# A change to a kernel

A Trainium2 kernel in Tile. Each change is traced through the code before it is run; then its result is given, and at the end why.

## The inputs

From the reference program:

~~~python
D_MODEL = 1024
BATCH = 1
SEQ = 1024
DEPTH = 1
PLE_DIM = 256
BRANCH_WIDTH = D_MODEL // 2
N_BRANCH = 3
FOX_HEAD_DIM = 64
FOX_HEADS = BRANCH_WIDTH // FOX_HEAD_DIM
FOX_WIDTH = FOX_HEADS * FOX_HEAD_DIM
FOX_BLOCK = 128
SC_WIDTH = BRANCH_WIDTH
SC_KERNEL = 3
DN_HEAD_DIM = 128
DN_HEADS = BRANCH_WIDTH // DN_HEAD_DIM
DN_WIDTH = DN_HEADS * DN_HEAD_DIM
DN_CONV = 4
DN_CHUNK = 64
D_FF = 128 * ((8 * D_MODEL // 3 + 127) // 128)
FFN_CONV = 3
EPS = 1e-6
IN_SIZES = (3 * FOX_WIDTH, FOX_HEADS, 3 * SC_WIDTH, 3 * DN_WIDTH, DN_HEADS, DN_HEADS, DN_WIDTH, N_BRANCH * D_MODEL)
IN_WIDTH = sum(IN_SIZES)
kernel_name = 'hybrid_fox_shortconv_gdn_parallel_block'
~~~

The reference program's inputs, by name, type and shape:

~~~text
x: float32 [1, 1024, 1024]
p: float32 [1, 1, 1024, 256]
g_mix: float32 [1, 1024]
w_in: float32 [1, 1024, 8208]
b_fox_f: float32 [1, 8]
fox_q_gain: float32 [1, 64]
fox_k_gain: float32 [1, 64]
sc_conv_w: float32 [1, 3, 512]
dn_conv_w: float32 [1, 4, 1536]
dn_a_log: float32 [1, 4]
dn_dt_bias: float32 [1, 4]
dn_norm_gain: float32 [1, 128]
w_branch: float32 [1, 3, 512, 1024]
w_o: float32 [1, 1024, 1024]
g_ffn: float32 [1, 1024]
w_up: float32 [1, 1024, 5632]
ffn_conv_w: float32 [1, 3, 5632]
w_down: float32 [1, 2816, 1024]
g_ple: float32 [1, 1024]
w_ple_gate: float32 [1, 1024, 1024]
w_ple: float32 [1, 256, 1024]
~~~

## The kernel

This version passes the check below. Parts that the changes do not touch are left out, as marked.

~~~python
from contextlib import ExitStack, contextmanager
import concourse.bass as bass
import concourse.tile as tile
from concourse import mybir
from concourse._compat import with_exitstack
F32 = mybir.dt.float32
F32R = mybir.dt.float32r
AF = mybir.ActivationFunctionType
ALU = mybir.AluOpType
AX = mybir.AxisListType
P = 128
T = 1024
D = 1024
KT = D // P
NF = 22
EPS = 1e-6
BIG = 1e30
LOG2E = 1.4426950408889634
LN2_HI, LN2_LO = 0.693145751953125, 1.4286068203094172e-6
ROUND = 1.5 * 2**23
# ... lines 21 to 26 stand in the diff
        "fox": [["", "", "", "s"],
                ["k", "gs", "", ""],
                ["", "", "", ""],
                ["", "v", "", ""],
                ["ks", "", "k", "k"],
                ["", "", "g", ""],
                ["", "", "", "s"],
                ["v", "s", "g", ""]]}
NB = (slice(0, 512), slice(512, 1024))
C_G1, C_G2, C_G3, C_QG, C_KG, C_SC, C_DN, C_NG, C_FF = 0, 8, 16, 24, 25, 26, 38, 86, 87
NCOL = C_FF + 132
U_FQ, U_FK, U_FV, U_SB, U_SC, U_SV, U_DN, U_Z, U_GT = 0, 4, 8, 12, 16, 20, 24, 36, 40
@with_exitstack
def hybrid_block(ctx: ExitStack, tc: tile.TileContext, I, out, dbg=None):
    nc = tc.nc
    dbg = dbg or {}
    V, S, G, Q = nc.vector, nc.scalar, nc.gpsimd, nc.sync
    uid = [0]
    def nm(s):
        uid[0] += 1
        return f"{s}_{uid[0]}"
    cp = ctx.enter_context(tc.tile_pool(name="cp", bufs=1))
    wp = ctx.enter_context(tc.tile_pool(name="wp", bufs=2))
    xp = ctx.enter_context(tc.tile_pool(name="xp", bufs=16))
    dr = ctx.enter_context(tc.tile_pool(name="dr", bufs=1, space=bass.MemoryType.DRAM))
    scopes, homes = [], {}
    @contextmanager
    def phase(name, psum=None, **roles):
        with ExitStack() as es:
            def pool(n, **k):
                return es.enter_context(tc.tile_pool(name=n, bufs=1, reuse_waits="tile", **k))
            sb = pool(name)
            ps = pool(name + "p", space=bass.MemoryType.PSUM) if psum else None
            old = dict(homes)
            homes.update({r: (sb, n) for r, n in roles.items()})
            homes.update({r: (ps, n) for r, n in (psum or {}).items()})
            scopes.append(sb)
            yield
            scopes.pop()
            homes.clear()
            homes.update(old)
    def pt(tag, bufs, w=512, dt=F32):
        pool, n = homes.setdefault(tag, (scopes[-1], bufs))
        return pool.tile([P, w], dt, tag=tag, name=nm(tag), bufs=n)
    def bank(role):
        pool, n = homes[role]
        return pool.tile([P, 512], F32, tag=role, name=nm(role), bufs=n)
    def mmb():
        return bank("mm")
    def smb():
        return bank("sm")
    def evb():
        return bank("ev")
    def tmp(role="tmp", dt=F32, w=512):
        return pt(role if role in homes else "tmp", 0, 516, dt)[:, 0:w]
    def small(n):
        return cp.tile([P, 8], F32, tag="small", name=nm("small"), bufs=24)[:, 0:n]
    def const(shape, dt, name):
        return cp.tile(shape, dt, tag=name, name=name)
    S.preload_act_table_set("natural_log_exp_and_others")
    cst = const([P, 7, P], F32, "cst")
    cols = const([P, NCOL], F32, "cols")
    rows = const([P, 16], F32, "rows")
    Q.dma_start(cols, I["cols"])
    ident, Uf, maskI, maskS, caus, bdf, off32 = (cst[:, i, :] for i in range(7))
    ones_r = const([P, P], F32R, "ones_r")
# ... lines 93 to 114 stand in the diff
            for j in range(kts):
                h, l = mov[j]
                wh, wl = w[(koff + j) // 4]
                sl = slice((koff + j) % 4 * P, (koff + j) % 4 * P + P)
                mm(ps, wh[:, sl], h[:, NB[nb]], j == 0, False)
# ... lines 120 to 125 stand in the diff
        if t is None:
            t = tmp("t") if w == 512 else small(w)
        S.activation(t, ps, AF.Ln, scale=scale)
        S.activation(y, t, AF.Exp, scale=-0.5)
        S.activation(t, y, AF.Square)
        V.scalar_tensor_tensor(out=t, in0=t, scalar=(0.5 if neg else -0.5) * scale, in1=ps, op0=ALU.mult, op1=ALU.mult)
        return t, y
    def newton(o, t, y, neg=False):
        V.scalar_tensor_tensor(out=o, in0=t, scalar=-1.5 if neg else 1.5, in1=y, op0=ALU.add, op1=ALU.mult)
    def norm_operand(kt, x, c):
        h, l = (xp.tile([P, T], F32R, tag="xg", name=nm("xg")) for _ in range(2))
        for nb in range(2):
            S.activation(h[:, NB[nb]], x[:, NB[nb]], AF.Copy, scale=col(c + kt))
            V.scalar_tensor_tensor(out=l[:, NB[nb]], in0=x[:, NB[nb]], scalar=col(c + kt),
                                   in1=h.bitcast(F32)[:, NB[nb]], op0=ALU.mult, op1=ALU.subtract)
        return h, l
    def sumsq(acc, x, first, eng=(G, G)):
        for nb in range(2):
            if first:
                S.activation(acc[nb], x[:, NB[nb]], AF.Square)
            else:
                sq = tmp("sq")
                S.activation(sq, x[:, NB[nb]], AF.Square)
                eng[nb].tensor_tensor(out=acc[nb], in0=acc[nb], in1=sq, op=ALU.add)
    def make_rstd(acc):
        r = cp.tile([P, T], F32, tag="rs", name=nm("rs"))
        for nb in range(2):
            h, l = tmp("h", F32R), tmp("l", F32R)
            S.activation(h, acc[nb], AF.Copy)
            V.scalar_tensor_tensor(out=l, in0=acc[nb], scalar=D * EPS / P, in1=h.bitcast(F32),
                                   op0=ALU.add, op1=ALU.subtract)
            ps = smb()
            mm(ps, ones_r, h, True, False)
            mm(ps, ones_r, l, False, True)
            newton(r[:, NB[nb]], *rsqrt(ps, 1.0 / D))
        return r
    ydr = [[dr.tile([P, T], F32, tag=f"y{b}{j}", name=f"y{b}{j}") for j in range(4)] for b in range(3)]
    ydn = dr.tile([P, 4, T], F32, tag="ydn", name="ydn")
    qdr = dr.tile([P, 4, T], F32, tag="qdr", name="qdr")
    kdr = dr.tile([P, 4, T], F32, tag="kdr", name="kdr")
# ... lines 166 to 171 stand in the diff
                                          ("beta", "eG", "eGt", "kdx", "nbe", "ssqq"))
    bd_r = const([P, P], F32R, "bd_r")
    U_r = const([P, P], F32R, "U_r")
    early = {}
    def first_norm():
        ones_f = pt("ones_f", 1, P)
        V.memset(ones_f, 1.0)
        V.tensor_copy(ones_r, ones_f)
        wsr, wsp = pt("wsr", 1, P), pt("wsp", 1, 256, F32R)
        pair = wsp.rearrange("p (k t c) -> p k t c", t=2, c=16)
        Q.dma_start(wsr, I["wsm"])
        S.activation(pair[:, :, 0], wsr.rearrange("p (k c) -> p k c", c=16), AF.Copy)
        V.tensor_tensor(out=pair[:, :, 1], in0=wsr.rearrange("p (k c) -> p k c", c=16),
                        in1=pair[:, :, 0].bitcast(F32), op=ALU.subtract)
        acc = [pt("acc", 2) for _ in range(2)]
        xr, xg = [pt("xr", 8, T) for _ in range(KT)], []
        for kt in range(KT):
            Q.dma_start(xr[kt], I["xT"][kt])
            xg.append(norm_operand(kt, xr[kt], C_G1))
            if kt == 1:
                early[U_FQ] = wload(I["win"][U_FQ])
        Q.dma_start(cst, I["cst"])
        Q.dma_start(rows, I["rows"])
# ... lines 195 to 197 left out
        for nb in range(2):
            for kt in range(KT):
                h, l = xg[kt]
                for n, x in ((32, h), (16, l)) if kt == 0 else ((16, l), (32, h)):
                    mm(few[nb][:n], wsp[:, kt * 32 : kt * 32 + n], x[:, NB[nb]], kt == 0 and n == 32,
                       kt == KT - 1 and n == 32)
        for kt in range(KT):
            sumsq(acc, xr[kt], kt == 0, (V, G))
        return xg, make_rstd(acc), few
    def exp32(x):
        n, r, k = (pt(t, 1, x.shape[-1]) for t in ("en", "er", "Yz"))
        k = k.bitcast(mybir.dt.int32)
        V.tensor_scalar(out=x, in0=x, scalar1=87.0, scalar2=-87.0, op0=ALU.min, op1=ALU.max)
        V.tensor_scalar(out=n, in0=x, scalar1=LOG2E, scalar2=ROUND, op0=ALU.mult, op1=ALU.add)
        V.tensor_scalar(out=n, in0=n, scalar1=-ROUND, scalar2=None, op0=ALU.add)
        V.tensor_scalar(out=k, in0=n, scalar1=127.0, scalar2=None, op0=ALU.add)
        V.tensor_scalar(out=k, in0=k, scalar1=23, scalar2=None, op0=ALU.logical_shift_left)
        V.scalar_tensor_tensor(out=r, in0=n, scalar=-LN2_HI, in1=x, op0=ALU.mult, op1=ALU.add)
        V.scalar_tensor_tensor(out=r, in0=n, scalar=-LN2_LO, in1=r, op0=ALU.mult, op1=ALU.add)
        V.tensor_scalar(out=x, in0=r, scalar1=1.0 / 5040, scalar2=None, op0=ALU.mult)
        for c in (720, 120, 24, 6, 2, 1):
            V.scalar_tensor_tensor(out=x, in0=x, scalar=1.0 / c, in1=r, op0=ALU.add, op1=ALU.mult)
        V.scalar_tensor_tensor(out=x, in0=x, scalar=1.0, in1=k.bitcast(F32), op0=ALU.add, op1=ALU.mult)
    def few_logits(few):
        sm32 = pt("sm32", 1, T)
        for nb, ps in enumerate(few):
            V.tensor_tensor(out=sm32[:32, NB[nb]], in0=ps[:32], in1=rs[:32, NB[nb]], op=ALU.mult)
# ... lines 225 to 230 left out
        V.tensor_tensor(out=smt, in0=smt, in1=both[:, :, 1], op=ALU.add)
        return smt
    def scalars(smt):
# ... lines 234 to 241 left out
        V.scalar_tensor_tensor(out=Y[:, :, 0:8], in0=smt[:, :, 0:8], scalar=-1.0,
                               in1=rows[:, 0:8].unsqueeze(1).to_broadcast([P, 8, 8]),
                               op0=ALU.mult, op1=ALU.subtract)
        V.tensor_tensor(out=Y[:, :, 8:12], in0=smt[:, :, 12:16],
                        in1=rows[:, 8:12].unsqueeze(1).to_broadcast([P, 8, 4]), op=ALU.add)
        V.scalar_tensor_tensor(out=Ye, in0=Y, scalar=-1.0, in1=Y, op0=ALU.mult, op1=ALU.min)
# ... lines 248 to 251 left out
        V.tensor_scalar(out=z, in0=e, scalar1=2.0, scalar2=None, op0=ALU.add)
        V.reciprocal(z, z)
        V.scalar_tensor_tensor(out=z, in0=z, scalar=2.0, in1=e, op0=ALU.mult, op1=ALU.mult)
        V.scalar_tensor_tensor(out=q, in0=z, scalar=0.25, in1=z, op0=ALU.mult, op1=ALU.mult)
        V.tensor_scalar(out=a, in0=q, scalar1=1.0 / 17, scalar2=None, op0=ALU.mult)
        for c in (15, 13, 11, 9, 7, 5, 3):
            V.scalar_tensor_tensor(out=a, in0=a, scalar=1.0 / c, in1=q, op0=ALU.add, op1=ALU.mult)
        V.scalar_tensor_tensor(out=a, in0=a, scalar=1.0, in1=z, op0=ALU.add, op1=ALU.mult)
        V.scalar_tensor_tensor(out=y[:, 0:96], in0=y[:, 0:96], scalar=0.0, in1=a, op0=ALU.max, op1=ALU.add)
        lf = flat("er")
        V.tensor_scalar(out=byc(lf)[:, 0:8, :], in0=Y[:, :, 0:8].rearrange("p t c -> p c t"), scalar1=-1.0,
                        scalar2=None, op0=ALU.mult)
        V.scalar_tensor_tensor(out=byc(lf)[:, 8:12, :], in0=Y[:, :, 8:12].rearrange("p t c -> p c t"), scalar=-1.0,
                               in1=ye[:, 96:100].unsqueeze(2).to_broadcast([P, 4, 8]), op0=ALU.mult, op1=ALU.mult)
        lfh, lfl = (pt(n, 1, 96, F32R) for n in ("lfh", "lfl"))
        split(lfh, lfl, lf[:, 0:96])
        V.tensor_scalar(out=beta, in0=smt[:, :, 8:12].rearrange("p t c -> p c t"), scalar1=-80.0, scalar2=None,
                        op0=ALU.max)
        S.activation(beta, beta, AF.Exp, scale=-1.0)
        S.activation(beta, beta, AF.Ln, bias=1.0)
        S.activation(beta, beta, AF.Exp, scale=-1.0)
        ptot, pg = smb(), smb()
        for m, o in ((ones_r, ptot), (U_r, pg)):
            mm(o[:, 0:96], m, lfh, True, False)
            mm(o[:, 0:96], m, lfl, False, True)
# ... lines 277 to 279 left out
        for t in range(7):
            V.tensor_tensor(out=cpre[:, 0:8, t + 1], in0=cpre[:, 0:8, t], in1=tot[:, 0:8, t], op=ALU.add)
        V.tensor_tensor(out=gall, in0=pg[:, 0:96].rearrange("p (c t) -> p c t", t=8), in1=cpre, op=ALU.add)
# ... lines 283 to 286 left out
        Q.dma_start(cdr.rearrange("c (t i) -> (c t) i", i=P), gt[:96])
        S.activation(eG, Gc, AF.Exp)
        S.activation(eGt, tot[:, 8:12, :], AF.Exp)
        V.tensor_tensor(out=kdx, in0=tot[:, 8:12, :], in1=Gc, op=ALU.subtract)
        S.activation(kdx, kdx, AF.Exp)
        V.scalar_tensor_tensor(out=nbe, in0=eG, scalar=-1.0, in1=beta, op0=ALU.mult, op1=ALU.mult)
    def sq_sum(x, m, eps, q):
        h, l = tmp("h", F32R), tmp("l", F32R)
        S.activation(h, x, AF.Square)
        G.tensor_tensor(out=q, in0=x, in1=x, op=ALU.mult)
        V.scalar_tensor_tensor(out=l, in0=q, scalar=eps, in1=h.bitcast(F32), op0=ALU.add, op1=ALU.subtract)
        ps = evb()
        mm(ps, m, h, True, False)
        mm(ps, m, l, False, True)
        return ps
    def conv_in(nb, prev, k):
        cv = tmp("cv", w=516)
        if nb == 0:
            G.memset(cv[:, 0 : k - 1], 0.0)
        else:
            G.tensor_copy(cv[:, 0 : k - 1], prev[:, 512 : 512 + k - 1])
        return cv
    def conv_out(cv, c0, k):
        o = tmp("o")
        S.activation(o, cv[:, 0:512], AF.Copy, scale=col(c0))
        for i in range(1, k):
            V.scalar_tensor_tensor(out=o, in0=cv[:, i : i + 512], scalar=col(c0 + i), in1=o,
                                   op0=ALU.mult, op1=ALU.add)
        return o
    def short_conv(j):
        hold = {}
        def ev_sc(nb, ps):
            t = pt("sc", 3)
            V.tensor_tensor(out=t, in0=ps, in1=rs[:, NB[nb]], op=ALU.mult)
            hold["c", nb] = t
        def ev_sv(nb, ps):
            cv = conv_in(nb, hold.get(("cv", 0)), 3)
            hold["cv", nb] = cv
            t = cv[:, 2:514]
            V.tensor_tensor(out=t, in0=ps, in1=rs[:, NB[nb]], op=ALU.mult)
            G.tensor_tensor(out=t, in0=t, in1=hold["c", nb], op=ALU.mult)
            o = conv_out(cv, C_SC + 3 * j, 3)
            y = hold["c", nb]
            G.tensor_tensor(out=y, in0=o, in1=rs[:, NB[nb]], op=ALU.mult)
            hold["y", nb] = y
        def ev_sb(nb, ps):
            y = hold["y", nb]
            V.tensor_tensor(out=y, in0=ps, in1=y, op=ALU.mult)
            Q.dma_start(ydr[1][j][:, NB[nb]], y)
        def run(kind):
            u, f = {"c": (U_SC, ev_sc), "v": (U_SV, ev_sv), "b": (U_SB, ev_sb)}[kind]
            dense(wload(I["win"][u + j]), KT, xg, f)
        return run
    def fox_proj(j):
        def st():
            return pt("st", 10, T, F32R)
        qs, kh, kl, vs = [], [], [], []
        def evac_qk(isq):
            def f(nb, ps):
                s = NB[nb]
                u = tmp("o")
                V.tensor_tensor(out=u, in0=ps, in1=rs[:, s], op=ALU.mult)
                q = tmp("sg")
                t, y = rsqrt(sq_sum(u, bd_r, EPS, q), 1.0 if isq else 1.0 / 64, neg=isq, t=q)
                G.tensor_tensor(out=u, in0=u, in1=y, op=ALU.mult)
                newton(u, t, u, neg=isq)
                g = col(C_QG if isq else C_KG)
                def low(o, i, hi):
                    V.scalar_tensor_tensor(out=o, in0=u[i], scalar=g[i], in1=hi.bitcast(F32)[i, s],
                                           op0=ALU.mult, op1=ALU.subtract)
                for e in range(2):
                    a, b = slice(64 * e, 64 * e + 64), slice(64 - 64 * e, 128 - 64 * e)
                    if isq:
                        S.activation(qs[e][a, s], u[a], AF.Copy, scale=g[a])
                        low(qs[e][b, s], a, qs[e])
                    else:
                        S.activation(kh[e][a, s], u[a], AF.Copy, scale=g[a])
                        S.activation(kh[e][b, s], u[a], AF.Copy, scale=g[a])
                        low(kl[e][a, s], a, kh[e])
                        S.activation(kl[e][b, s], kl[e].bitcast(F32)[a, s], AF.Copy)
# ... lines 367 to 390 left out
        for nb in range(2):
# ... lines 392 to 394 left out
    def softmax(e, b, cb, cd, qs, kh, kl, vs):
        pr = []
        for s in range(2):
            qt = 2 * b + s
            n = (qt + 1) * P
            sp, mn, sm = [], small(4), small(4)
# ... lines 401 to 432 left out
    def weigh(j, e, b, pr, vs):
        a, b_ = slice(64 * e, 64 * e + 64), slice(64 - 64 * e, 128 - 64 * e)
        py = bank("py")
        def values(i, w, h, l):
            last = i == b
# ... lines 438 to 460 left out
        V.tensor_tensor(out=yt[a, 0:256], in0=py[a, 0:256], in1=yt[a, 256:512], op=ALU.add)
# ... lines 462 to 473 left out
    gdr = {}
    def sigmoid(o):
        sg = tmp("sg")
        V.tensor_scalar(out=sg, in0=o, scalar1=-80.0, scalar2=None, op0=ALU.max)
        S.activation(sg, sg, AF.Exp, scale=-1.0)
        S.activation(sg, sg, AF.Ln, bias=1.0)
        S.activation(sg, sg, AF.Exp, scale=-1.0)
        return sg
    def silu(o):
        sg = sigmoid(o)
        G.tensor_tensor(out=o, in0=o, in1=sg, op=ALU.mult)
        return sg
    def gate_tile(b, dt):
# ... lines 487 to 490 left out
        gdr[b, dt] = dr.tile([P, T], F32, tag=f"g{b}{dt}", name=f"g{b}{dt}")
# ... lines 492 to 499 left out
    def dn_tile(kind, h):
        hold = {}
        ki = "qkv".index(kind)
        def f(nb, ps):
            cv = conv_in(nb, hold.get(0), 4)
# ... lines 505 to 507 left out
            sg = silu(o)
# ... lines 509 to 520 left out
        S.activation(e, e, AF.Exp, scale=sign)
        return gb, e
    def dn_solve():
        A, TT = (pt(n, 1, 4096).rearrange("p (x j) -> p x j", j=P) for n in ("A", "TT"))
        G.memset(TT, 0.0)
        for c in range(8):
            _, ee = decay(c, maskS, ALU.max, -1.0)
# ... lines 528 to 537 left out
        for b in range(4):
            p = slice(32 * b, 32 * b + 32)
# ... lines 540 to 543 left out
        for r in range(1, 32):
# ... lines 545 to 547 left out
            V.tensor_reduce(out=TL[:, r, 0:r], in_=pv, axis=AX.X, op=ALU.add, negate=True)
        for b in range(4):
            p = slice(32 * b, 32 * b + 32)
            V.transpose(out=TT[p, :, p].rearrange("p x c -> p c x"), in_=TL[p].rearrange("p r c -> p c r"))
        Ac, Tc = ([x[:, 4 * c : 4 * c + 4, :] for c in range(8)] for x in (A, TT))
        Xs, ws, w2s = [], {}, {}
        def to64(c):
            Xt = pt("X", 8)
            G.memset(Xt, 0.0)
            for b in range(4):
                p = slice(32 * b, 32 * b + 32)
                V.transpose(out=chunk(Xt)[p, :, p], in_=Tc[c][p, :, p])
            Xs.append(Xt)
            A1 = pt("A1", 1)
            G.tensor_tensor(out=chunk(A1), in0=Ac[c], in1=cbc(off32), op=ALU.mult)
            pw = smb()
            for h in range(4):
                mm(pw[:, hs(h)], A1[:, hs(h)], Xt[:, hs(h)], True, True)
            ws[c] = pt("sw", 2)
            S.activation(ws[c], pw, AF.Copy)
        def add64(c):
            px, pt_ = smb(), smb()
            for h in range(4):
                mm(px[:, hs(h)], Tc[c][:, h, :], ws[c][:, hs(h)], True, True)
            for h in range(4):
                mm(pt_[:, hs(h)], ws[c][:, hs(h)], Tc[c][:, h, :], True, True)
            V.tensor_tensor(out=Xs[c], in0=Xs[c], in1=px, op=ALU.subtract)
            V.tensor_tensor(out=Tc[c], in0=Tc[c], in1=chunk(pt_), op=ALU.subtract)
        def to128(c):
            p2 = smb()
            for h in range(4):
                mm(p2[0:64, h * 64 : h * 64 + 64], Ac[c][64:128, h, 0:64], chunk(Xs[c])[64:128, h, 64:128], True, True)
            w2s[c] = pt("w2", 2, 256)
            S.activation(w2s[c][0:64], p2[0:64, 0:256], AF.Copy)
        def add128(c):
            p3 = smb()
            for h in range(4):
                f = slice(h * 64, h * 64 + 64)
                mm(p3[0:64, f], Tc[c][0:64, h, 0:64], w2s[c][0:64, f], True, True)
            S.activation(chunk(Xs[c])[0:64, :, 64:128], p3[0:64, 0:256].rearrange("p (h c) -> p h c", c=64),
                         AF.Copy, scale=-1.0)
        for k in range(11):
            for i, f in enumerate((to64, add64, to128, add128)):
# ... lines 591 to 593 left out
    def dn_prep(c):
        kc, qc, vc = pt("ks", 2), pt("qc", 2), pt("vc", 2)
        for t, d in ((kc, kdr), (qc, qdr), (vc, vdr)):
            Q.dma_start(chunk(t), d[:, :, hs(c)])
        kdt, bv, pd, qe = (pt(t, 2) for t in ("kdt", "bv", "pd", "qe"))
# ... lines 599 to 601 left out
        V.tensor_tensor(out=chunk(kdt), in0=chunk(pk_), in1=bc(kdx, c), op=ALU.mult)
# ... lines 603 to 605 left out
        V.tensor_tensor(out=chunk(bv), in0=chunk(pv_), in1=bc(beta, c), op=ALU.mult)
        S.activation(qe, qc, AF.Square)
        pq_ = evb()
        for h in range(4):
            mm(pq_[:, h : h + 1], qe[:, hs(h)], Uf[:, 127:128], True, True)
# ... lines 611 to 613 left out
        G.tensor_tensor(out=qe, in0=qe, in1=qc, op=ALU.mult)
        ps = evb()
        for h in range(4):
            mm(ps[:, hs(h)], kc[:, hs(h)], qc[:, hs(h)], True, True)
        V.tensor_tensor(out=pd, in0=ps, in1=et, op=ALU.mult)
        return kc, kdt, bv, pd, qe
    def dn_state(c, Sst, X, kc, kdt, bv, pd, qe):
        w = bv
        if c:
            w = pt("w", 1)
            pa = smb()
            for h in range(4):
                mm(pa[:, hs(h)], kc[:, hs(h)], Sst[:, hs(h)], True, True)
            for h in range(4):
                V.scalar_tensor_tensor(out=w[:, hs(h)], in0=pa[:, hs(h)], scalar=nbe[:, h, c : c + 1],
                                       in1=bv[:, hs(h)], op0=ALU.mult, op1=ALU.add)
        pvn = smb()
        for h in range(4):
            mm(pvn[:, hs(h)], X[:, hs(h)], w[:, hs(h)], True, True)
        vn = pt("vn", 2)
        S.activation(vn, pvn, AF.Copy)
# ... lines 635 to 637 left out
        for h in range(4):
            mm(pst_[:, hs(h)], kdt[:, hs(h)], vn[:, hs(h)], True, True)
# ... lines 640 to 642 left out
        else:
            for h in range(4):
                V.scalar_tensor_tensor(out=Sn[:, hs(h)], in0=Sst[:, hs(h)], scalar=eGt[:, h, c : c + 1],
                                       in1=pst_[:, hs(h)], op0=ALU.mult, op1=ALU.add)
        return vn, Sn
    def dn_out(c, Sst, vn, pd, qe):
        po = bank("po")
        for h in range(4):
            if c:
                mm(po[:, hs(h)], qe[:, hs(h)], Sst[:, hs(h)], True, False)
            mm(po[:, hs(h)], pd[:, hs(h)], vn[:, hs(h)], c == 0, True)
        so, s2, ro = small(4), small(4), small(4)
        for h in range(4):
            S.activation(dump(), po[:, hs(h)], AF.Square, accum_out=so[:, h : h + 1])
        V.tensor_scalar(out=s2, in0=ssq_q[:, :, c], scalar1=EPS, scalar2=P * EPS, op0=ALU.add, op1=ALU.mult)
        V.scalar_tensor_tensor(out=so, in0=so, scalar=1.0 / P, in1=s2, op0=ALU.mult, op1=ALU.add)
        newton(ro, *rsqrt(so, 1.0))
        o = pt("on", 1)
        V.tensor_tensor(out=chunk(o), in0=chunk(po), in1=ro.unsqueeze(2).to_broadcast(eb), op=ALU.mult)
# ... lines 662 to 665 left out
        S.activation(yo, pot, AF.Copy, scale=col(C_NG))
        Q.dma_start(ydn[:, :, hs(c)], chunk(yo))
# ... lines 668 to 673 left out
    def mark():
        marks.append(pe[0].ins)
    def filler(kinds, back=LAG):
        for k in kinds:
            if spare.get(k):
                with tc.issue_after(marks[max(0, len(marks) - 1 - back)]):
                    spare[k].pop(0)()
    with phase("fx", psum=dict(mm=MM, ev=1), cv=3, o=3, sg=2, h=1, l=1, y=1, sc=3,
               smt=1, Y=1, ye=1, en=1, er=1, Yz=1, Yq=1, lfh=1, lfl=1):
        with phase("f0", psum=dict(sm=4), tmp=8):
            xg, rs, few = first_norm()
            smt = few_logits(few)
        with phase("f1", psum=dict(sm=SM1, py=1, pq=PQ)):
# ... lines 687 to 693 left out
            for j in range(4):
                for e in range(2):
                    hd = attention_head(j, e)
                    for b in range(4):
# ... lines 698 to 703 left out
                        if j < 3 and e == 0 and b == 3:
                            proj.append(fox_proj(j + 1))
# ... lines 706 to 710 left out
        with phase("f2", psum=dict(sm=SM2, po=1), X=8, et=2):
            filler("kkkk")
            mark()
            with phase("f2s"):
# ... lines 715 to 718 left out
            with phase("f2t"):
                preps = [dn_prep(0), dn_prep(1)]
                Ss, vns = [None], []
                for c in range(9):
                    if c < 8:
                        vn, Sn = dn_state(c, Ss[c], Xs[c], *preps[c])
                        vns.append(vn)
                        Ss.append(Sn)
                        mark()
                    if c:
                        dn_out(c - 1, Ss[c - 1], vns[c - 1], *preps[c - 1][3:])
                    if 2 <= c + 1 < 8:
                        preps.append(dn_prep(c + 1))
# ... lines 732 to 871 stand in the diff
            for j in range(4):
                Q.dma_start(o[j], ydn[:, j, :] if b == 2 else ydr[b][j])
def layout(inputs):
    import numpy as np
    a = {k: np.asarray(v) for k, v in inputs.items()}
    f32 = np.float32
    def units(w, kt):
        m = w.shape[1] // P
        return np.ascontiguousarray(w.reshape(kt, P, m, P).transpose(2, 1, 0, 3).reshape(m, P, kt * P))
    w_in = a["w_in"][0]
    big = [w_in[:, 0:1536], w_in[:, 1544:3080], w_in[:, 3080:4616], w_in[:, 4624:8208]]
    small = np.concatenate([w_in[:, 1536:1544], w_in[:, 4616:4624]], axis=1)
    o = {}
    o["xT"] = np.ascontiguousarray(a["x"][0].T.reshape(KT, P, T))
    o["pT"] = np.ascontiguousarray(a["p"][0, 0].T.reshape(2, P, T))
    o["win"] = np.concatenate([units(w, KT) for w in big], axis=0)
    o["wsm"] = np.ascontiguousarray(small.reshape(KT, P, 16).transpose(1, 0, 2).reshape(P, KT * 16))
    wb = a["w_branch"][0].reshape(3, 4, P, 4, 2, P)
    o["wbr"] = np.ascontiguousarray(wb.transpose(0, 3, 2, 4, 1, 5).reshape(12, P, 1024))
    o["wo"] = units(a["w_o"][0], KT)
    o["wup"] = units(a["w_up"][0], KT)
    wd = a["w_down"][0].reshape(NF, P, 4, 2, P)
    o["wdn"] = np.ascontiguousarray(np.concatenate(
        [wd[f0:f1].transpose(1, 2, 3, 0, 4).reshape(P, -1) for f0, f1 in GROUPS], axis=1))
    o["wpg"] = units(a["w_ple_gate"][0], KT)
    wp = a["w_ple"][0].reshape(2, P, 2, 4, P)
    o["wple"] = np.ascontiguousarray(wp.transpose(2, 1, 3, 0, 4).reshape(2, P, 1024))
    def cols(v):
        return v.reshape(-1, P).T
    def taps(w):
        k, c = w.shape
        return w.reshape(k, c // P, P).transpose(2, 1, 0).reshape(P, -1)
    o["cols"] = np.ascontiguousarray(np.concatenate([
        cols(a["g_mix"][0]), cols(a["g_ffn"][0]), cols(a["g_ple"][0]),
        cols(np.concatenate([a["fox_q_gain"][0]] * 2)), cols(np.concatenate([a["fox_k_gain"][0]] * 2)),
        taps(a["sc_conv_w"][0]), taps(a["dn_conv_w"][0]), cols(a["dn_norm_gain"][0]), taps(a["ffn_conv_w"][0]),
    ], axis=1))
    row = np.concatenate([a["b_fox_f"][0], a["dn_dt_bias"][0], a["dn_a_log"][0]])
    o["rows"] = np.ascontiguousarray(np.broadcast_to(row, (P, 16)))
    i, j = np.arange(P)[:, None], np.arange(P)[None, :]
    z = f32(0)
    o["cst"] = np.stack([
        (i == j).astype(f32), (i <= j).astype(f32),
        np.where(j >= i, f32(BIG), f32(-BIG)), np.where(j < i, f32(-BIG), f32(BIG)), np.where(j <= i, z, f32(BIG)),
        (i // 64 == j // 64).astype(f32),
        ((i // 64 == j // 64) & (i // 32 == j // 32 + 1)).astype(f32),
    ], axis=1).astype(f32)
    return o
def kernel(**inputs):
    import numpy as np
# ... lines 922 to 928 stand in the diff
        hybrid_block(tc, I, out)
    r = run_bass_kernel_spmd(nc, [arrays], core_ids=[0])
    got = np.asarray(r.results[0]["outT"])
    return np.ascontiguousarray(got.reshape(D, T).T).reshape(1, T, D)
~~~

## The check

Each version is built for the chip and then run in the instruction-level simulator with its race detector on. The run must end, and the outputs must be finite and agree with the reference within bounds. A version can fail by a data race, a semaphore race, a deadlock, NaN or inf, wrong values, a read of memory that it has not written, or a refusal by the build. The simulator fills memory that was never written with NaN and refuses most reads of bytes that still belong to an earlier tile. Tile gives a tile its slot at its first write; tiles of one tag take their slots in the order in which the code first writes them, while other ready work may be reordered; a deadlock over slots is found when the kernel is built. The race detector takes semaphore waits and drains, with what follows from them, as order. Queue order serves between TensorE's matmuls and transposes, except in the row-tile case below; on another engine it does not order a compute instruction's write after an earlier compute instruction's read, whatever the distance. It also counts as data races, when nothing orders them, two engines on one PSUM bank and 32-partition quadrant, reads included; two matmuls from different row tiles of one tiling mode into one bank and quadrant; and two Pool instructions in which different Q7 cores both read or both write the same 16 partitions, the cores being counted from each operand's start partition. A wait on an engine's compute instruction covers its earlier compute instructions. Most reads of SBUF or PSUM bytes last written under another tensor's name are refused, padding included.

## Change 1, to the kernel above

~~~diff
--- before.py
+++ after.py
@@ -21,6 +21,8 @@
 GROUPS = [(0, 4), (4, 8), (8, 12), (12, 16), (16, 19), (19, 22)]
 TC_ARGS = dict(schedule_with_timeline_sim=True)
 LAG, NDVE, WPOOL = 5, 1, 1
+WR, WO, SUMS, SUBS = 2, 5, "gvgv", "vvvvvvg"
+PLAIN = 2
 MM, PQ, SM1, SM2 = 2, 2, 2, 4
 PLAN = {"start": "kgs", "tail": "", "solve": "zzzzzvvvv",
         "steps": ["zs", "sz", "zs", "s", "s", "ks", "g", "sgs", "gs"],
@@ -93,22 +95,25 @@
     def col(i):
         return cols[:, i : i + 1]
     pe = [None]
-    def mm(o, l, r, start, stop):
-        pe[0] = nc.tensor.matmul(o, lhsT=l, rhs=r, start=start, stop=stop)
+    def mm(o, l, r, start, stop, more=False):
+        pe[0] = nc.tensor.matmul(o, lhsT=l, rhs=r, start=start, stop=stop, skip_group_check=more)
     def split(h, l, x, eng=None):
         S.activation(h, x, AF.Copy)
         (eng or V).tensor_tensor(out=l, in0=x, in1=h.bitcast(F32), op=ALU.subtract)
     weng = [G if WPOOL else V]
+    def wraw(src, n=1024):
+        wr = wp.tile([P, 1024], F32, tag="wr", name=nm("wr"), bufs=WR)
+        Q.dma_start(wr[:, :n], src)
+        return wr
+    def wsplit(x, eng):
+        m = x.shape[-1]
+        w = wp.tile([P, 1024], F32R, tag="wo", name=nm("wo"), bufs=WO)
+        h, l = w[:, 0:m], w[:, 512 : 512 + m]
+        split(h, l, x, eng)
+        return h, l
     def wload(src, n=1024, eng=None):
-        wr = wp.tile([P, 1024], F32, tag="wr", name=nm("wr"), bufs=2)
-        Q.dma_start(wr[:, :n], src)
-        parts = []
-        for c in range(0, n, 512):
-            m = min(512, n - c)
-            h, l = (wp.tile([P, 512], F32R, tag=t, name=nm(t), bufs=3) for t in ("wh", "wl"))
-            split(h[:, :m], l[:, :m], wr[:, c : c + m], eng or weng[0])
-            parts.append((h, l))
-        return parts
+        wr = wraw(src, n)
+        return [wsplit(wr[:, c : min(c + 512, n)], eng or weng[0]) for c in range(0, n, 512)]
     def dense(w, kts, mov, evac, koff=0):
         for nb in range(2):
             ps = mmb()
@@ -120,6 +125,79 @@
                 mm(ps, wh[:, sl], l[:, NB[nb]], False, False)
                 mm(ps, wl[:, sl], h[:, NB[nb]], False, j == kts - 1)
             evac(nb, ps)
+    def product(ps, w, xs, more=False):
+        wh, wl = w
+        for j, x in enumerate(xs):
+            sl = slice(j * P, j * P + P)
+            h, l = x[:, 0:512], x[:, 512:1024]
+            mm(ps, wh[:, sl], h, j == 0 and not more, False, more)
+            mm(ps, wh[:, sl], l, False, False, more)
+            mm(ps, wl[:, sl], h, False, j == len(xs) - 1, more)
+    def operand(x, new):
+        o = new()
+        split(o[:, 0:512], o[:, 512:1024], x)
+        return o
+    def moving_sums(b1, b2, new, eng):
+        x11, x12, x21, x22 = b1[:, NB[0]], b1[:, NB[1]], b2[:, NB[0]], b2[:, NB[1]]
+        t3, t2 = pt("u", 4), pt("u", 4)
+        for e, o, x, y in zip(eng, (t3, x12, t2, x21), (x22, x12, x22, x21), (x12, x11, x12, t2)):
+            (G if e == "g" else V).tensor_tensor(out=o, in0=x, in1=y, op=ALU.subtract)
+        return {6: operand(t2, new), 5: operand(x12, new), 7: operand(t3, new), 4: operand(x21, new)}
+    def wpair(src, n=1024):
+        w = pt("wq", 3, 1024)
+        Q.dma_start(w[:, :n], src)
+        return w
+    def stationary(a, b, m):
+        a11, a12, a21, a22 = a[:, 0:m], a[:, m : 2 * m], b[:, 0:m], b[:, m : 2 * m]
+        s1, s2, s3, s4 = (pt("ws", 3)[:, 0:m] for _ in range(4))
+        for e, o, x, y, op in zip(SUMS, (s1, s2, s3, s4), (a21, s1, a11, a12), (a22, a11, a21, s2), (ALU.add,) + (ALU.subtract,) * 3):
+            (G if e == "g" else V).tensor_tensor(out=o, in0=x, in1=y, op=op)
+        return {k: lambda x=x, e=e: wsplit(x, G if e == "g" else V)
+                for k, x, e in zip((1, 4, 2, 6, 3, 7, 5), (a11, a22, a12, s2, s4, s3, s1), SUBS)}
+    def seven(pairs, xs):
+        old = None
+        for new in [*pairs, None]:
+            if new:
+                w, (c11, c12, c21, c22), done = new()
+                a, b, c = mmb(), mmb(), mmb()
+                s1, u2, v = pt("u", 4), pt("u", 4), pt("u", 4)
+                product(a, w[1](), xs[1])
+                S.activation(s1, a, AF.Copy)
+            if old:
+                oa, ob, ou2, ow, o12, o21, odone = old
+                product(oa, ow[3](), xs[3], True)
+                S.activation(o12, oa, AF.Copy)
+            if new:
+                product(c, w[2](), xs[2])
+                V.tensor_tensor(out=c11, in0=c, in1=s1, op=ALU.add)
+            if old:
+                product(ob, ow[4](), xs[4], True)
+                V.tensor_tensor(out=o21, in0=ob, in1=ou2, op=ALU.add)
+                odone()
+            if new:
+                product(a, w[6](), xs[6], True)
+                S.activation(u2, a, AF.Copy)
+                product(b, w[7](), xs[7])
+                product(a, w[5](), xs[5], True)
+                S.activation(v, a, AF.Copy)
+                V.tensor_tensor(out=c22, in0=b, in1=v, op=ALU.add)
+                old = a, b, u2, w, c12, c21, done
+    def plain(ws, xs, outs):
+        ps = [mmb() for _ in range(4)]
+        ws = [w() for w in ws]
+        for k in range(8):
+            kt, half = k // 2, k % 2
+            for m in range(2):
+                wh, wl = ws[2 * m + half]
+                sl = slice(kt * P, kt * P + P)
+                for nb in range(2):
+                    x = xs[half, nb][kt]
+                    h, l, o = x[:, 0:512], x[:, 512:1024], ps[2 * m + nb]
+                    mm(o, wh[:, sl], h, k == 0, False)
+                    mm(o, wh[:, sl], l, False, False)
+                    mm(o, wl[:, sl], h, False, k == 7)
+        for o, p in zip(outs, ps):
+            S.activation(o, p, AF.Copy)
     def rsqrt(ps, scale, neg=False, t=None):
         w = ps.shape[-1]
         y = tmp("y") if w == 512 else small(w)
@@ -166,6 +244,8 @@
     zdr = dr.tile([P, 4, T], F32, tag="zdr", name="zdr")
     cdr = dr.tile([12, T], F32, tag="cdr", name="cdr")
     vdr = dr.tile([P, 4, T], F32, tag="vdr", name="vdr")
+    x2dr, pdr = ([dr.tile([P, T], F32, tag=f"{n}{k}", name=f"{n}{k}") for k in range(8)] for n in ("x2d", "pd"))
+    adr = [dr.tile([P, T], F32, tag=f"ad{f}", name=f"ad{f}") for f in range(NF)]
     gall = const([P, 12, 8], F32, "gall")
     Gc = gall[:, 8:12, :]
     beta, eG, eGt, kdx, nbe, ssq_q = (const([P, 4, 8], F32, n) for n in
@@ -732,140 +812,173 @@
                     filler(PLAN["steps"][c], 1)
                 filler("zzzz" + "s" * 12, 0)
     weng[0] = V
+    def xgt():
+        return xp.tile([P, T], F32R, tag="xg", name=nm("xg"))
     def big(dt=F32):
-        return pt("a", 19, T, dt)
-    with phase("me", psum=dict(mm=4, sm=2), tmp=10):
-        merged = [big() for _ in range(8)]
-        mh = []
-        for bi, b in enumerate((1, 0, 2)):
-            ys = []
-            for j in range(4):
-                yr, h, l = big(), big(F32R), big(F32R)
-                Q.dma_start(yr, ydr[b][j] if b < 2 else ydn[:, j, :])
-                if b == 2:
-                    zr = big()
-                    Q.dma_start(zr, zdr[:, j, :])
-                    G.tensor_tensor(out=yr, in0=yr, in1=zr, op=ALU.mult)
-                split(h, l, yr)
-                ys.append((h, l))
-            for d2 in range(4):
-                sgs = {}
-                for dt in (2 * d2, 2 * d2 + 1):
+        return pt("a", 16, T, dt)
+    with phase("la", psum=dict(mm=6, sm=2), a=16):
+        with phase("me", tmp=9, sg=4, yr=6):
+            def yr():
+                return pt("yr", 6, T)
+            for b in (1, 0, 2):
+                for dt in range(8):
                     if (b, dt) in gdr:
+                        continue
+                    gdr[b, dt] = dr.tile([P, T], F32, tag=f"g{b}{dt}", name=f"g{b}{dt}")
+                    def ev_g(nb, ps, b=b, dt=dt):
+                        g = tmp()
+                        V.tensor_tensor(out=g, in0=ps, in1=rs[:, NB[nb]], op=ALU.mult)
+                        S.activation(g, g, AF.Sigmoid)
+                        Q.dma_start(gdr[b, dt][:, NB[nb]], g)
+                    dense(wload(I["win"][U_GT + 8 * b + dt]), KT, xg, ev_g)
+            merged = [big() for _ in range(8)]
+            for bi, b in enumerate((1, 0, 2)):
+                ys = []
+                for j in range(4):
+                    y, h, l = yr(), xgt(), xgt()
+                    Q.dma_start(y, ydr[b][j] if b < 2 else ydn[:, j, :])
+                    if b == 2:
+                        zr = yr()
+                        Q.dma_start(zr, zdr[:, j, :])
+                        G.tensor_tensor(out=y, in0=y, in1=zr, op=ALU.mult)
+                    split(h, l, y)
+                    ys.append((h, l))
+                for d2 in range(4):
+                    sgs = {}
+                    for dt in (2 * d2, 2 * d2 + 1):
                         for nb in range(2):
                             sgs[dt, nb] = pt("sg", 4)
                             Q.dma_start(sgs[dt, nb], gdr[b, dt][:, NB[nb]])
-                        continue
-                    def ev_g(nb, ps, dt=dt):
-                        sg = pt("sg", 4)
-                        V.tensor_tensor(out=sg, in0=ps, in1=rs[:, NB[nb]], op=ALU.mult)
-                        S.activation(sg, sg, AF.Sigmoid)
-                        sgs[dt, nb] = sg
-                    dense(wload(I["win"][U_GT + 8 * b + dt]), KT, xg, ev_g)
-                w = wload(I["wbr"][4 * b + d2])
-                for dt in (2 * d2, 2 * d2 + 1):
-                    def ev_b(nb, ps, dt=dt):
-                        m = merged[dt][:, NB[nb]]
-                        if bi == 0:
-                            V.tensor_tensor(out=m, in0=ps, in1=sgs[dt, nb], op=ALU.mult)
-                            return
-                        t = sgs[dt, nb]
-                        V.tensor_tensor(out=t, in0=ps, in1=t, op=ALU.mult)
-                        G.tensor_tensor(out=m, in0=m, in1=t, op=ALU.add)
-                    dense(w, 4, ys, ev_b, koff=4 * (dt % 2))
-        for dt in range(8):
-            h = xp.tile([P, T], F32R, tag="xg", name=nm("xg"))
-            l = big(F32R)
-            for nb in range(2):
-                split(h[:, NB[nb]], l[:, NB[nb]], merged[dt][:, NB[nb]])
-            mh.append((h, l))
-        x2 = [big() for _ in range(8)]
-        acc = [tmp() for _ in range(2)]
-        xg2 = []
-        for dt in range(8):
-            Q.dma_start(x2[dt], I["xT"][dt])
-            def ev_o(nb, ps, dt=dt):
-                V.tensor_tensor(out=x2[dt][:, NB[nb]], in0=ps, in1=x2[dt][:, NB[nb]], op=ALU.add)
-            dense(wload(I["wo"][dt]), KT, mh, ev_o)
-            sumsq(acc, x2[dt], dt == 0)
-            xg2.append(norm_operand(dt, x2[dt], C_G2))
-        rs2 = make_rstd(acc)
-        acts = {}
-        def up(f):
-            hold = {}
-            def evac(half):
-                def g(nb, ps):
-                    cv = conv_in(nb, hold.get((half, 0)), 3)
-                    hold[half, nb] = cv
-                    V.tensor_tensor(out=cv[:, 2:514], in0=ps, in1=rs2[:, NB[nb]], op=ALU.mult)
-                    o = conv_out(cv, C_FF + 3 * (half * NF + f), 3)
-                    if half == 0:
-                        sg = pt("sg", 4)
-                        S.activation(sg, o, AF.Sigmoid)
-                        G.tensor_tensor(out=sg, in0=o, in1=sg, op=ALU.mult)
-                        hold["a", nb] = sg
-                    else:
-                        if nb == 0:
-                            acts[f] = big(F32R), big(F32R)
-                        V.tensor_tensor(out=o, in0=o, in1=hold["a", nb], op=ALU.mult)
-                        h, l = acts[f]
-                        split(h[:, NB[nb]], l[:, NB[nb]], o)
-                return g
-            dense(wload(I["wup"][f]), KT, xg2, evac(0))
-            dense(wload(I["wup"][NF + f]), KT, xg2, evac(1))
-        def down(f0, f1):
-            n = f1 - f0
-            for d2 in range(4):
-                c0 = f0 * 1024 + d2 * 256 * n
-                w = wload(I["wdn"][:, c0 : c0 + 256 * n], 256 * n)
-                for dt in (2 * d2, 2 * d2 + 1):
-                    def ev(nb, ps, dt=dt):
-                        V.tensor_tensor(out=x2[dt][:, NB[nb]], in0=ps, in1=x2[dt][:, NB[nb]], op=ALU.add)
-                    dense(w, n, [acts[f] for f in range(f0, f1)], ev, koff=n * (dt % 2))
-        for f0, f1 in GROUPS:
-            for f in range(f0, f1):
-                up(f)
-            down(f0, f1)
-        acc = [tmp() for _ in range(2)]
-        xg3 = []
-        for dt in range(8):
-            sumsq(acc, x2[dt], dt == 0)
-            xg3.append(norm_operand(dt, x2[dt], C_G3))
-        rs3 = make_rstd(acc)
-        ph = []
-        for k in range(2):
-            pr_, h, l = big(), big(F32R), big(F32R)
-            Q.dma_start(pr_, I["pT"][k])
-            split(h, l, pr_)
-            ph.append((h, l))
-        for dt in range(8):
-            if dt % 4 == 0:
-                wple = wload(I["wple"][dt // 4])
-            last = dt == 7
-            parts = {}
-            def finish(nb, g, other):
-                V.tensor_tensor(out=g, in0=other, in1=g, op=ALU.mult)
-                V.tensor_tensor(out=g, in0=g, in1=x2[dt][:, NB[nb]], op=ALU.add)
-                Q.dma_start(out[dt][:, NB[nb]], g)
-            def ev_p(nb, ps):
-                if last:
-                    return finish(nb, parts[nb], ps)
-                parts[nb] = pt("sg", 4)
-                S.activation(parts[nb], ps, AF.Copy)
-            def ev_f(nb, ps, dt=dt):
-                g = tmp()
-                V.tensor_tensor(out=g, in0=ps, in1=rs3[:, NB[nb]], op=ALU.mult)
-                S.activation(g, g, AF.Sigmoid)
-                if last:
-                    parts[nb] = g
-                else:
-                    finish(nb, g, parts[nb])
-            def ple():
+                    w = wload(I["wbr"][4 * b + d2])
+                    for dt in (2 * d2, 2 * d2 + 1):
+                        def ev_b(nb, ps, dt=dt):
+                            m = merged[dt][:, NB[nb]]
+                            if bi == 0:
+                                V.tensor_tensor(out=m, in0=ps, in1=sgs[dt, nb], op=ALU.mult)
+                                return
+                            t = sgs[dt, nb]
+                            V.tensor_tensor(out=t, in0=ps, in1=t, op=ALU.mult)
+                            G.tensor_tensor(out=m, in0=m, in1=t, op=ALU.add)
+                        dense(w, 4, ys, ev_b, koff=4 * (dt % 2))
+            mh = []
+            for dt in range(8):
+                h, l = big(F32R), xgt()
+                for nb in range(2):
+                    split(h[:, NB[nb]], l[:, NB[nb]], merged[dt][:, NB[nb]])
+                mh.append((h, l))
+            acc = [tmp() for _ in range(2)]
+            x2s = []
+            for dt in range(8):
+                x2 = big()
+                Q.dma_start(x2, I["xT"][dt])
+                def ev_o(nb, ps):
+                    V.tensor_tensor(out=x2[:, NB[nb]], in0=ps, in1=x2[:, NB[nb]], op=ALU.add)
+                dense(wload(I["wo"][dt]), KT, mh, ev_o)
+                sumsq(acc, x2, dt == 0, (V, G))
+                Q.dma_start(x2dr[dt], x2)
+                x2s.append(x2)
+            rs2 = make_rstd(acc)
+            ph = []
+            for k in range(2):
+                pr_, h, l = yr(), pt("yr", 6, T, F32R), pt("yr", 6, T, F32R)
+                Q.dma_start(pr_, I["pT"][k])
+                split(h, l, pr_)
+                ph.append((h, l))
+            for dt in range(8):
+                if dt % 4 == 0:
+                    wple = wload(I["wple"][dt // 4])
+                def ev_p(nb, ps, dt=dt):
+                    t = tmp()
+                    S.activation(t, ps, AF.Copy)
+                    Q.dma_start(pdr[dt][:, NB[nb]], t)
                 dense(wple, 2, ph, ev_p, koff=2 * (dt % 4))
-            def gate():
+        with phase("up"):
+            def taps(cv, c0):
+                o = pt("o", 3, T)
+                S.activation(o, cv[:, 0:T], AF.Copy, scale=col(c0))
+                for i in (1, 2):
+                    V.scalar_tensor_tensor(out=o, in0=cv[:, i : i + T], scalar=col(c0 + i), in1=o,
+                                           op0=ALU.mult, op1=ALU.add)
+                return o
+            stored = []
+            def padded():
+                cs = pt("cg", 2, T + 4), pt("cw", 2, T + 4)
+                for c in cs:
+                    G.memset(c[:, 0:2], 0.0)
+                return cs
+            def spans(*cs):
+                return [c[:, 2 + 512 * nb : 514 + 512 * nb] for c in cs for nb in range(2)]
+            def gated(f, cg, cv):
+                o = taps(cg, C_FF + 3 * f)
+                sg = cg[:, 2 : T + 2]
+                S.activation(sg, o, AF.Sigmoid)
+                G.tensor_tensor(out=sg, in0=o, in1=sg, op=ALU.mult)
+                o = taps(cv, C_FF + 3 * (NF + f))
+                V.tensor_tensor(out=o, in0=o, in1=sg, op=ALU.mult)
+                stored.append(Q.dma_start(adr[f], o).ins)
+            def up(f):
+                w = stationary(wpair(I["wup"][f]), wpair(I["wup"][NF + f]), 512)
+                cg, cv = padded()
+                return w, spans(cg, cv), lambda: gated(f, cg, cv)
+            halves = {(h, nb): [] for h in range(2) for nb in range(2)}
+            for k in range(4):
+                for h in range(2):
+                    x = x2s[k + 4 * h]
+                    V.scalar_tensor_tensor(out=x, in0=x, scalar=col(C_G2 + k + 4 * h), in1=rs2, op0=ALU.mult, op1=ALU.mult)
+                    for nb in range(2):
+                        halves[h, nb].append(operand(x[:, NB[nb]], xgt))
+            xs = {1: halves[0, 0], 2: halves[1, 0], 3: halves[1, 1], 4: [], 5: [], 6: [], 7: []}
+            for f in range(PLAIN):
+                cg, cv = padded()
+                wa, wb = wpair(I["wup"][f]), wpair(I["wup"][NF + f])
+                plain([lambda x=x: wsplit(x, V) for x in (wa[:, 0:512], wa[:, 512:1024], wb[:, 0:512], wb[:, 512:1024])],
+                      halves, spans(cg, cv))
+                gated(f, cg, cv)
+                for k in (2 * f, 2 * f + 1):
+                    for i, t in moving_sums(x2s[k], x2s[k + 4], lambda: big(F32R), "vvvv").items():
+                        xs[i].append(t)
+            seven([lambda f=f: up(f) for f in range(PLAIN, NF)], xs)
+        with phase("do", tmp=8, sg=4):
+            acts = {}
+            def act(f):
+                r, h, l = pt("ar", 4, T), xgt(), xgt()
+                Q.dma_start(r, adr[f])
+                split(h, l, r)
+                acts[f] = h, l
+            x2 = [big() for _ in range(8)]
+            def down(f0, f1):
+                n = f1 - f0
+                for d2 in range(4):
+                    c0 = f0 * 1024 + d2 * 256 * n
+                    w = wload(I["wdn"][:, c0 : c0 + 256 * n], 256 * n)
+                    for dt in (2 * d2, 2 * d2 + 1):
+                        if f0 == 0:
+                            with tc.issue_after(stored[-1]):
+                                Q.dma_start(x2[dt], x2dr[dt])
+                        def ev(nb, ps, dt=dt):
+                            V.tensor_tensor(out=x2[dt][:, NB[nb]], in0=ps, in1=x2[dt][:, NB[nb]], op=ALU.add)
+                        dense(w, n, [acts[f] for f in range(f0, f1)], ev, koff=n * (dt % 2))
+            for f0, f1 in GROUPS:
+                for f in range(f0, f1):
+                    act(f)
+                down(f0, f1)
+            acc = [tmp() for _ in range(2)]
+            xg3 = []
+            for dt in range(8):
+                sumsq(acc, x2[dt], dt == 0)
+                xg3.append(norm_operand(dt, x2[dt], C_G3))
+            rs3 = make_rstd(acc)
+            for dt in range(8):
+                def ev_f(nb, ps, dt=dt):
+                    part = pt("sg", 4)
+                    Q.dma_start(part, pdr[dt][:, NB[nb]])
+                    g = tmp()
+                    V.tensor_tensor(out=g, in0=ps, in1=rs3[:, NB[nb]], op=ALU.mult)
+                    S.activation(g, g, AF.Sigmoid)
+                    V.tensor_tensor(out=g, in0=part, in1=g, op=ALU.mult)
+                    V.tensor_tensor(out=g, in0=g, in1=x2[dt][:, NB[nb]], op=ALU.add)
+                    Q.dma_start(out[dt][:, NB[nb]], g)
                 dense(wload(I["wpg"][dt]), KT, xg3, ev_f)
-            for part in (gate, ple) if last else (ple, gate):
-                part()
     for n, o in dbg.items():
         if n.startswith("y"):
             b = int(n[1])
@@ -922,7 +1035,7 @@
     import concourse.bacc as bacc
     from concourse.bass_utils import run_bass_kernel_spmd
     arrays = layout(inputs)
-    nc = bacc.Bacc("TRN2", target_bir_lowering=False, num_devices=1)
+    nc = bacc.Bacc("TRN2", target_bir_lowering=False, num_devices=1, dynamic_dma_scratch_size=1024)
     I = {n: nc.dram_tensor(n, a.shape, F32, kind="ExternalInput").ap() for n, a in arrays.items()}
     out = nc.dram_tensor("outT", (KT, P, T), F32, kind="ExternalOutput").ap()
     with tile.TileContext(nc, **TC_ARGS) as tc:
~~~

### Trace

1. The diff, hunk by hunk.
 - New constants: `WR`=2, `WO`=5, `SUMS`, `SUBS`, `PLAIN`=2.
 - `mm` gains `skip_group_check`. `wload` is recast as `wraw`/`wsplit`, with tag `wo` (5 slots of [128,1024] F32R) in place of `wh`/`wl`.
 - New helpers: `product`, `operand`, `moving_sums` (tag `u`, 4), `wpair` (`wq`, 3), `stationary` (`ws`, 3), `seven` (three `mm` banks per unit), `plain` (four banks).
 - New DRAM tiles `x2dr`, `pdr`, `adr`.
 - The tail becomes phases `la` (`a`=16, `mm`=6, `sm`=2), holding `me`, `up` and `do`.
 - The DMA scratch is cut to 1024.

2. Is the seven-product arithmetic right?
 - A's rows are the units `f` and `NF + f`, and its columns are the K halves. B's columns are the token halves.
 - `stationary` gives s1=a21+a22, s2=s1-a11, s3=a11-a21, s4=a12-s2.
 - `moving_sums` gives t3=x22-x12, T1=x12-x11 in place, t2=x22-T1, and x21-t2, the negative of the usual T4.
 - Bank `a` holds P1, then P1+P6 (`u2`), then +P5 (`v`), then +P3, which is C12.
 - Bank `c` plus `s1` is P2+P1, which is C11. `b`+`v` is C22.
 - `ob` gains the negated P4, and with `u2` it is C21.
 - The spans order `cg` nb0, nb1, `cv` nb0, nb1 matches. The values are right.

3. Do the restarted groups keep their PSUM sums?
 - `product(a, w[6](), xs[6], True)` issues every matmul with start False onto a bank whose columns P1 wrote.
 - The Trainium skill's PSUM page says such a matmul adds where the bit is set, and that ScalarE and VectorE accesses change no bits.
 - Each bank is 512 fp32 wide and belongs to one tile, so no other `first_mm` clears it.
 - Tile orders the `S.activation` reads against the later matmuls.

4. Bank count: does `seven` run out of `mm`?
 - Unit n holds a, b, c, and unit n+1 takes three more, making 6.
 - `c` is done after `c11`. `oa` and `ob` end in trip n+1, before trip n+2 needs them.
 - `plain` takes 4 at a time. With `sm`=2 the total is 8 banks, which is exactly all.

5. `ws` has 3 slots for four tiles. Does `s4` block for ever?
 - s1, s2 and s3 fill the slots. s4 reads s2, so s2 cannot be the one freed first.
 - s3 is read only by `w[7]`, and s1 by s2 and `w[5]`. Neither split needs the new s4, since `w[3]` of this unit comes in the next trip.
 - Other ready work may pass the waiting write, so s4 takes the slot of s3 after `w[7]`.
 - In the next unit s1 and s2 find two free slots. s3 waits for the old `w[3]`, which needs only the old s4 and a `wo` slot.
 - `wo` runs w1, old w3, w2, old w4, w6, w7, w5, and each tile is freed by its own product. This closes.

6. `wq` (3): unit n's second tile lives until `ow[4]` in trip n+1, together with both tiles of n+1. That is 3. The first tile is freed by s4, which step 5 lets run. `u` (4): old `u2`, then new `s1`, `u2`, `v` is 4, which suffices.

7. Space in `up`, per partition.
 - `a` 65536, `xg` 65536, `wr` 8192, `wo` 20480.
 - `o` 12288, `cg` and `cw` 2×4112 each = 16448, `wq` 12288, `ws` 6144, `u` 8192.
 - Visible constants: `cst` 3584, `cols` 876, `rows` 64, three F32R matrices 1536, `gall` 384, six others 768, `small` 768, `rs` 4096. Sum 12076.
 - The total is 227180, against 229376-1024=228352. It fits if the omitted lines add no more than 1172 bytes of constants; they are not shown.

8. `xg` (16).
 - `ys` and `mh` follow the gates, which were the last readers of the original 16.
 - In `up`, `halves` is 4×2×2=16 operands, filling it exactly. Their sources are the `x2s` tiles, which sit in `a` and not in `xg`, so no operand waits for its own source.
 - 12 of the 16 stay live through `seven`.

9. `a` (16) in `me`: `merged` takes 8 and the `mh` highs take 8. Each `merged` tile frees after its split, and the eight `x2` tiles take those slots. After the last `wo` product the 8 highs free. At the start of `up`, 8 slots hold `x2s` and 8 are free.

10. `a` in `up`: `moving_sums(x2s[k], x2s[k + 4], lambda: big(F32R), "vvvv")` creates four [128,1024] tiles per k, for k=0..3, so 16 in total. All are appended to `xs[4..7]`. Does the last one find a slot?
 - k=0: 8 sources + 4 operands = 12. `x2s[0]` and `x2s[4]` have no later reader, leaving 10.
 - k=1: 10+4 = 14, then 12.
 - k=2: 12+4 = 16, then 14 (12 operands, `x2s[3]`, `x2s[7]`).
 - k=3: the return line writes in the order `6: operand(t2, new), 5: operand(x12, new), 7: operand(t3, new), 4: operand(x21, new)`. Operands 6 and 5 bring it to 16.
 - x12 lies in `x2s[3]`. After operand 5 that tile has no reader left, so operand 7 takes its slot. Now 15 operands and `x2s[7]` are held, which is 16.
 - Operand 4 needs a slot for its first write, `S.activation(h, x, AF.Copy)`, and its x is x21, a slice of `x2s[7]`. That tile is freed only after operand 4 has read it.

11. Can any of the 15 operands be freed first? Their readers are products 4 to 7 of units f=2..21. Each of the 15 is read again by the last unit. Product 4 of the first unit already needs the missing `xs[4]` tile, and unit 3's `odone` and bank releases come behind it. So no operand's last reader can run before operand 4.

12. Could another home give `a` more room? `phase("la", ..., a=16)` sets the role. `me` and `up` do not override it, and `pt` passes `bufs=n` from the role. Slots are per tile, so the dead x22 half of `x2s[7]` cannot be freed alone. Reordering other work does not help, because first writes within a tag keep code order. The need is 17 tiles against 16 slots on every schedule.

13. Remaining places, briefly.
 - `adr` is written in `gated` and read in `act` under the same tiles.
 - `x2dr` is stored before the in-place gain, and Tile tracks that read before the overwrite.
 - `padded` zeroes columns 0:2, and the spans fill 2:1026. `taps` reads up to 1026, so all of it is written.
 - GpSimd's operands here are all in SBUF.

14. Weighing: the arithmetic, PSUM use and the other tags hold. The slot cycle on `a` is certain and is met while the kernel is being built, before any value could be computed. The unseen constants leave a small chance of a space refusal. The forecast is a deadlock over `a`, between operand 4 of k=3 and the release of `x2s[7]`.

Verdict before the run: it deadlocks (chance of passing: 4 in 100).

### Result

The version deadlocked.

~~~text
DeadlockException: Deadlock detected!
Tile wr_2663_14490 (needed by I-14491, InstDMACopy from kernel.py::106) is waiting for a slot of tag 'wr' of pool 'wp' (bufs=2); all of that tag's slots are held by wr_2649_14358, wr_2656_14424.
Tile a_2168_11399 (needed by I-11400, InstActivation from kernel.py::101) is waiting for a slot of tag 'a' of pool 'la' (bufs=16); all of that tag's slots are held by a_2038_10712, a_2133_11200, a_2134_11203, a_2135_11206, a_2136_11209, a_2139_11218, a_2140_11221, a_2141_11224, a_2142_11227, a_2159_11372, a_2160_11375, a_2161_11378, a_2162_11381, a_2165_11390, a_2166_11393, a_2167_11396.
Tile cw_2218_11663 (needed by I-11665, InstMemset from kernel.py::907) is waiting for a slot of tag 'cw' of pool 'up' (bufs=2); all of that tag's slots are held by cw_2176_11415, cw_2195_11517.
Tile cg_2217_11662 (needed by I-11664, InstMemset from kernel.py::907) is waiting for a slot of tag 'cg' of pool 'up' (bufs=2); all of that tag's slots are held by cg_2175_11414, cg_2194_11516.
Tile ws_2239_11803 (needed by I-11807, InstTensorTensor from kernel.py::154) is waiting for a slot of tag 'ws' of pool 'up' (bufs=3); all of that tag's slots are held by ws_2236_11800, ws_2237_11801, ws_2238_11802.
Tile u_2224_11671 (needed by I-11794, InstActivation from kernel.py::182) is waiting for a slot of tag 'u' of pool 'up' (bufs=4); all of that tag's slots are held by u_2181_11422, u_2200_11524, u_2222_11669, u_2223_11670.
Tile mm_2244_11814 (needed by I-11853, InstMatmult from kernel.py::99) is waiting for a slot of tag 'mm' of pool 'lap' (bufs=6); all of that tag's slots are held by mm_2178_11419, mm_2197_11521, mm_2219_11666, mm_2220_11667, mm_2221_11668, mm_2242_11812.
Tile wo_2254_11894 (needed by I-11895, InstActivation from kernel.py::101) is waiting for a slot of tag 'wo' of pool 'wp' (bufs=5); all of that tag's slots are held by wo_2205_11574, wo_2228_11720, wo_2249_11834, wo_2250_11850, wo_2251_11866.
[cut]
~~~

## Trying a fix

Step 10 found it. The waiting `a_2168` is operand 4 of k=3. The sixteen holders are `a_2038`, the source `x2s[7]`, and fifteen operands, `a_2133` to `a_2167`. A repair must home one operand elsewhere; `xg` has four slots after `plain`, since `seven` never reads `halves[0, 1]`.

~~~diff
--- before.py
+++ after.py
@@ -936,5 +936,5 @@
                 gated(f, cg, cv)
                 for k in (2 * f, 2 * f + 1):
-                    for i, t in moving_sums(x2s[k], x2s[k + 4], lambda: big(F32R), "vvvv").items():
+                    for i, t in moving_sums(x2s[k], x2s[k + 4], xgt if k == 3 else lambda: big(F32R), "vvvv").items():
                         xs[i].append(t)
             seven([lambda f=f: up(f) for f in range(PLAIN, NF)], xs)
~~~

The k=3 operands take the four `xg` slots of `halves[0, 1]`, whose last readers are the matmuls of the second `plain`, which need none of these operands. Then `a` peaks at 16 during k=2 and holds 12 in `seven`, while `xg` holds exactly 16. No space is added. The waits on `cg`, `ws`, `u`, `mm`, `wo` and `wr` stand behind product 4. What remains is a fault that the deadlock hid, such as wrong values. Chance of passing: 87 in 100.

The patched version passed the check.

The pass confirms that four free `xg` slots break the cycle on `a`; the patched version was not run on a chip. The patch cures the fault and keeps the change. "A repair must home one operand elsewhere" is too strong: writing the x21 difference to a separate `u` tile would also release `x2s[7]` first. Moving all four k=3 operands, where one sufficed, gives up some freedom to start them before the second `plain` has read the tiles of `halves[0, 1]`.

## Why change 1 failed

Tile's rule, as stated with the check, decides the case: a tile gets its slot at its first write, and first writes of one tag keep code order. An operand whose source holds a slot of its own tag can therefore never start when every other slot of the tag is held by a tile whose last reader comes behind that operand. Before the change no `moving_sums` existed, and `norm_operand` wrote tag `xg` from sources in tag `a`, so those operands never waited on their own sources' slots.

On a chip. The build stops while the instructions are being ordered, so no program exists and nothing reaches a chip.

The trace in hindsight. The forecast of a deadlock was right. Steps 10 to 12 decided it: the counts 10, 12, 14 and 16 recount correctly, and so do the 17 tiles needed at the end. Step 11 goes too far in putting unit 3's bank releases as a whole behind product 4. `product(oa, ow[3](), xs[3], True)` and the copy after it need no `xs[4]`, so bank `a` can be released, while bank `b` waits for product 4. The step's conclusion about the fifteen operands stands.

Step 7's sum of 227180 left a doubt over constants in omitted lines. It also leaves out the padding of SBUF tiles to 32 bytes per partition, as for the 4112 bytes of `cg`, so the room was a little less than 1172 bytes. The patched version keeps every tag's size and slot count, so its pass settles that the space suffices. It also settles steps 4 to 6, since the same `mm`, `ws`, `wq` and `u` counts build there. The small chance of a space refusal in step 14 falls with them. Step 8's remark that 12 of the 16 `xg` tiles stay live through `seven` points to the spare slots that the repair used.

To carry over. When a loop replaces source tiles by new tiles of the same tag, count the slots at every trip. Where they are all held, check whether the next new tile's first write reads the very tile whose slot it needs, with no other holder able to be freed first.
